# A change to a kernel

A Trainium2 kernel in raw Bass. Each change is traced through the code before it is run; then its result is given, and at the end why.

## The inputs

From the reference program:

~~~python
D_MODEL = 1024
BATCH = 1
SEQ = 256
DEPTH = 1
CHUNK = 64
EPS = 1e-6
N_BRANCH = 2
CONV_DIM = D_MODEL
CONV_WIDTH = 3
SSM_EXPAND = 2
D_SSM = SSM_EXPAND * D_MODEL
SSM_HEAD_DIM = 64
SSM_HEADS = D_SSM // SSM_HEAD_DIM
SSM_GROUPS = 8
SSM_STATE = 128
SSM_CONV_WIDTH = 4
SSM_CONV_DIM = D_SSM + 2 * SSM_GROUPS * SSM_STATE
DT_MIN = 1e-3
DT_MAX = 1e-1
D_FF = 4 * D_MODEL
N_MOD = 6
HEAD_DIM = 64
FOX_HEADS = 8
DIFF_HEADS = 4
FOX_WIDTH = FOX_HEADS * HEAD_DIM
DIFF_WIDTH = DIFF_HEADS * 2 * HEAD_DIM
MIX_WIDTH = FOX_WIDTH + DIFF_WIDTH
IN_WIDTH = 3 * FOX_WIDTH + FOX_HEADS + 3 * DIFF_WIDTH
D_FF_2 = ((8 * D_MODEL // 3 + 255) // 256) * 256
BLOCK_Q = 128
_drawn_inputs = setup_inputs
def setup_inputs(seed=0):
    out = dict(first_inputs(seed))
    for name, value in second_inputs(seed + 1).items():
        if name != "x":
            out[name + "_2"] = value
    return out
def setup_inputs(seed=0):
    import zlib
    import numpy as np
    out = dict(_drawn_inputs(seed))
    spreads = {}
    factors = {'ssm_conv_b': 8.0,
     'd_skip': 7.037,
     'ssm_norm_w': 3.275,
     'ln1_g_2': 8.0,
     'ln2_g_2': 8.0,
     'b_f_2': 8.0,
     'fox_qk_g_2': 8.0,
     'diff_qk_g_2': 8.0,
     'diff_lam_2': 3.197,
     'diff_norm_g_2': 26.428}
    for name, (base, spread) in spreads.items():
        noise = np.random.default_rng([zlib.crc32(name.encode()), seed]).standard_normal(out[name].shape)
        drawn = base * np.exp(spread * noise) if base else spread * noise
        out[name] = __import__('jax').numpy.asarray(drawn.astype(out[name].dtype))
    for name, factor in factors.items():
        out[name] = (out[name] * factor).astype(out[name].dtype)
    return out
~~~

## The kernel

This version passes the check below. Parts that the changes do not touch are left out, as marked.

~~~python
from contextlib import ExitStack
import numpy as np
import concourse.bass as bass
from concourse import mybir
F32 = mybir.dt.float32
F32R = mybir.dt.float32r
I32 = mybir.dt.int32
ALU = mybir.AluOpType
ACT = mybir.ActivationFunctionType
AX_X = mybir.AxisListType.X
P = 128
T = 256
TT = T // P
D = 1024
KB = D // P
CW = 256
NB = CW // P
DSSM = 2 * D
HEADS = 32
GROUPS = 8
HD = 64
DFF1 = 4 * D
# ... lines 23 to 26 left out
NRAW, NHL, NACC, NF = 3, 3, 3, 4
STAGGER = 448
C2_GAP = 4
NA0 = 2 * D // CW
U1, YC, YS, MG, U2, HID, U3, MX, U4, HID2 = 0, 8, 16, 32, 40, 48, 80, 88, 96, 104
class Step:
    def __init__(self, kind, j, part, kts, cols, act, kt0=0, k=0, nk=1):
        self.kind, self.j, self.part, self.kts, self.cols = kind, j, part, kts, cols
# ... lines 35 to 40 left out
        self.full = kts * cols == KB * CW
        self.tile = None
def plan():
    steps = []
    def add(kind, j, w, r0, rows, c0, cols, act, kt0=0, k=0, nk=1):
        steps.append(Step(kind, j, (w, r0, rows, c0, cols), rows // P, cols, act, kt0, k, nk))
    w_in = "w_in"
    GL, CB, CC, CX, Z, XBC = 0, 2 * D, 3 * D, 4 * D, 5 * D, 5 * D + DSSM
    DT = XBC + DSSM + 2 * GROUPS * P
    add("dt", 0, w_in, 0, D, DT, HEADS, U1)
    for j in range(16):
        add("xbc", j, w_in, 0, D, XBC + (2 * j + 16) % 32 * P, CW, U1)
    for j in range(4):
        add("cc", j, w_in, 0, D, CC + j * CW, CW, U1)
        add("cx", j, w_in, 0, D, CX + j * CW, CW, U1)
        add("cb", j, w_in, 0, D, CB + j * CW, CW, U1)
    def gated_conv(j):
        add("gc", j, w_in, 0, D, GL + j * CW, CW, U1)
        add("co", j, "w_conv_out", 0, D, j * CW, CW, YC)
    for j in range(2):
        gated_conv(j)
    for j in range(8):
        add("z", j, w_in, 0, D, Z + j * CW, CW, U1)
    for j in range(2, 4):
        gated_conv(j)
    for j in range(4):
        add("gs", j, w_in, 0, D, GL + D + j * CW, CW, U1)
        for k in range(2):
            add("so", j, "w_ssm_out", k * D, D, j * CW, CW, YS, k * KB, k, 2)
    for j in range(4):
        add("wo", j, "w_o", 0, D, j * CW, CW, MG)
    for j in range(DFF1 // CW):
        add("up", j, "w_up", 0, D, j * CW, CW, U2)
    for j in range(4):
        for k in range(4):
            add("dn", j, "w_down", k * D, D, j * CW, CW, HID, k * KB, k, 4)
    w2 = "w_in_2"
    for kind, j, c0 in (("dq", 0, 1544), ("dk", 0, 2056), ("dv", 0, 2568), ("fg", 0, 1536),
                        ("dq", 1, 1800), ("dk", 1, 2312), ("dv", 1, 2824),
                        ("fq", 0, 0), ("fk", 0, 512), ("fq", 1, 256), ("fk", 1, 768), ("fv", 0, 1024), ("fv", 1, 1280)):
        add(kind, j, w2, 0, D, c0, 8 if kind == "fg" else CW, U3)
    for j in range(4):
        add("o2", j, "w_out_2", 0, D, j * CW, CW, MX)
    for j in range(DFF2 // CW):
        add("gt", j, "w_gate_2", 0, D, j * CW, CW, U4)
        add("u2", j, "w_up_2", 0, D, j * CW, CW, U4)
    for j in range(4):
        for k, rows in enumerate((D, D, DFF2 - 2 * D)):
            add("d2", j, "w_down_2", k * D, rows, j * CW, CW, HID2, k * KB, k, 3)
    g = 0
    for s in steps:
# ... lines 92 to 97 left out
    for n, s in enumerate(steps):
        if s.kind in ("dt", "up", "dq", "gt") and s.j == 0:
            s.group = 3 if s.kind == "dt" else 2
            for m in range(1, s.group):
                steps[n + m].group = 0
    turn = 0
    spare = {}
    for n, s in enumerate(steps):
        if s.k:
            s.banks = steps[n - 1].banks
            continue
        s.banks = []
        for nb in range(NB):
# ... lines 111 to 116 left out
        if s.group == 3:
            spare[n + 1], spare[n + 2] = [None, "M0"], ["M1", "M2"]
# ... lines 119 to 121 left out
    for s in steps:
        s.tile = counts[s.full]
        counts[s.full] += 1
    return steps
def tile_rows(w, part, kts):
    name, r0, rows, c0, cols = part
    return w[name][0][r0:r0 + rows, c0:c0 + cols].reshape(kts, P, cols).transpose(1, 0, 2).reshape(P, kts * cols)
N_VEC = 3 * HEADS + 8 + 4 * HD
def param_rows(w):
    rows = np.zeros((3, P, P), np.float32)
    at = 0
    for name in ("ln1", "ln2", "b_ada", "b_ada_2"):
        v = w[name].reshape(-1, P)
# ... lines 135 to 137 left out
    for name in ("conv_w", "ssm_norm_w", "final_norm", "ln1_g_2", "ln2_g_2", "ssm_conv_b"):
        v = w[name].reshape(-1, P)
# ... lines 140 to 142 left out
        v = w[name][0]
        rows[1, at:at + 2, 0:HD] = v
        rows[1, at:at + 2, HD:P] = v
        at += 2
    rows[1, at:at + 1] = w["diff_norm_g_2"]
# ... lines 148 to 154 stand in the diff
    first = {}
    for n, s in enumerate(steps):
        first.setdefault((s.kind, s.j, s.k), n)
    start_of = {}
    for n, s in enumerate(steps):
        start_of.setdefault(s.kind, n)
    QK_ORDER = [(s.kind, s.j) for s in steps if s.kind in ("dq", "dk", "fq", "fk")]
# ... lines 162 to 164 left out
    NCOL = 12 * KB - NB * NA0
    C2COL = 48 - NB * NA0
# ... lines 167 to 171 left out
    def col_ready(c):
        return col_step[c - NB * NA0 - 1] + 2
# ... lines 174 to 180 left out
    stream = [("ada", 0), ("ada", 1), ("ada", 2), ("step", 0), ("step", 1), ("ada", 3), ("ada", 4), ("step", 2)]\
        + [("ada", n) for n in range(5, NA0)]
    for n in range(3, NS):
# ... lines 184 to 186 left out
    with ExitStack() as ctx, ExitStack() as programs:
        def sb(name, shape, dt=F32, stack=ctx):
            return stack.enter_context(nc.sbuf_tensor(name, shape, dt))
# ... lines 190 to 195 left out
        S = Sems()
        raw = sb("raw", [P, NRAW, KB, CW])
        w_hi = sb("w_hi", [P, NHL, KB, CW], F32R)
        w_lo = sb("w_lo", [P, NHL, KB, CW], F32R)
# ... lines 200 to 202 left out
        arena = ExitStack()
        xs = sb("xs", [P, 16, T], F32, arena)
        bct = sb("bct", [P, 16, T], F32, arena)
        xdt = sb("xdt", [P, TT, DSSM], F32, arena)
        ych = sb("ych", [P, KB, T], F32R, arena)
        ycl = sb("ycl", [P, KB, T], F32R, arena)
        mc = sb("mc", [P, KB, T], F32, arena)
        arena.close()
        arena = ExitStack()
        sb("skip_xs", [P, 16, T], F32, arena)
        ysh = sb("ysh", [P, 16, T], F32R, arena)
        ysl = sb("ysl", [P, 16, T], F32R, arena)
        arena.close()
        arena = ExitStack()
        hidh = sb("hidh", [P, 32, T], F32R, arena)
        hidl = sb("hidl", [P, 32, T], F32R, arena)
        arena.close()
        arena = ExitStack()
        qk = sb("qk", [P, 16, T], F32, arena)
        v = sb("v", [P, TT, D], F32, arena)
        mxh = sb("mxh", [P, KB, T], F32R, arena)
        mxl = sb("mxl", [P, KB, T], F32R, arena)
# ... lines 225 to 234 stand in the diff
        gain = sb("gain", [P, 5, KB])
        small = sb("small", [P, 16])
        ident = sb("ident", [P, P])
        ones = sb("ones", [P, P])
        blk64 = sb("blk64", [P, P])
# ... lines 240 to 258 left out
        arena = ExitStack()
        cum_t = sb("cum_t", [P, 3 * P], F32R, arena)
        arena.close()
        maps = sb("maps", [P, 3 * 2 * 3 * P])
        seg, ex, sc = (maps[:, i * 6 * P:(i + 1) * 6 * P].rearrange("p (a b) -> p a b", b=3 * P) for i in range(3))
        colw = sb("colw", [P, 2, D])
# ... lines 265 to 275 left out
        dt_sb = sb("dt_sb", [P, TT, HEADS])
        dta = sb("dta", [P, TT, 2 * HEADS])
        nac = sb("nac", [P, TT, HEADS])
        hb = par_all[:, 3 * P:3 * P + 3 * HEADS].rearrange("p (a b) -> p a b", b=HEADS)
# ... lines 280 to 285 stand in the diff
        acc = [ctx.enter_context(nc.psum_tensor(f"acc{i}", [P, 512], F32)) for i in range(NACC)]
        M0, M1, M2, M3, M4 = (ctx.enter_context(nc.psum_tensor(f"m{i}", [P, 512], F32)) for i in range(5))
        BANK = {f"acc{i}": b for i, b in enumerate(acc)} | {"M0": M0, "M1": M1, "M2": M2}
        ln_cols, ada_b = par[:, 0, 0:16], par[:, 0, 16:112]
# ... lines 290 to 292 left out
        SH = [mod[:, 0:8], mod[:, 24:32], None, mod[:, 48:56], mod[:, 72:80]]
        SCL = [mod[:, 8:16], mod[:, 32:40], None, mod[:, 56:64], mod[:, 80:88]]
        GATE = [mod[:, 16:24], mod[:, 40:48], mod[:, 64:72], mod[:, 88:96]]
# ... lines 296 to 298 left out
        def dest(i):
            for base, hi, lo, n0 in ((HID2, hidh, hidl, 0), (U4, uh, ul, 0), (MX, mxh, mxl, None), (U3, uh, ul, 0),
                                     (HID, hidh, hidl, 0), (U2, uh, ul, 0), (MG, ych, ycl, 0), (YS, ysh, ysl, 0),
                                     (YC, ych, ycl, 0), (U1, uh, ul, 0)):
                if i >= base:
                    b = i - base
                    if n0 is None:
                        b = (b + 4) % 8
                    return hi[:, b, :], lo[:, b, :]
        def operands(base):
# ... lines 309 to 318 stand in the diff
                return "qk_raw", NB * QK_ORDER.index((s.kind, s.j)) + nb + 1
            return {
                "dt": ("dt_z", nb + 1), "fg": ("fg_z", nb + 1), "xbc": ("conv_done", i + 1), "cc": ("cc_out", i + 1),
                "cx": ("cx_in", i + 1), "cb": ("f_ready", YC + i + 1), "gc": ("gate", i + 1), "gs": ("gate", 9 + i),
# ... lines 323 to 346 left out
        def split_late(n):
            return I0 <= n < start_of["o2"]
# ... lines 349 to 351 left out
        for s_ in steps:
            unfinished.append(unfinished[-1] + (not s_.last))
        def wait_step(eng, n):
            if steps[n].last:
                eng.wait_ge(S("acc_ready"), steps[n].g + NB)
            else:
                eng.wait_ge(S("part_done"), unfinished[n + 1])
        block = programs.enter_context(nc.Block())
        @block.sync
# ... lines 361 to 366 stand in the diff
                    if n == C2COL:
                        sp.wait_ge(S("col_sum"), n)
                        sp.dma_start(cact[:, :], a["c_rows"][1:2, :].to_broadcast([P, D])).then_inc(S("c2_in"), 16)
                    if n >= 2:
                        sp.wait_ge(S("col_sum"), n - 1)
                    sp.dma_start(colw[:, n % 2, :], a["ada_cols"][n]).then_inc(S(f"col_in{n % 2}"), 16)
                    continue
# ... lines 374 to 387 stand in the diff
            sp.wait_ge(S("out_done"), 16 * KB)
        @block.gpsimd
        def _(pool):
            pool.memset(ident[:, :], 0.0).then_inc(S("pc"), 1)
            pool.memset(ones[:, :], 1.0).then_inc(S("pc"), 1)
            pool.memset(blk64[:, :], 0.0).then_inc(S("pc"), 1)
            pool.memset(tri[:, :], 1.0).then_inc(S("pc"), 1)
            pool.memset(mask_st[:, :], 0.0).then_inc(S("pc"), 1)
            pool.memset(mask_ts[:, :], 0.0).then_inc(S("pc"), 1)
            pool.memset(eps[:, 0:1], EPS).then_inc(S("pc"), 1)
            pool.memset(stg[:, :, 0:3], 0.0).then_inc(S("pc"), 1)
            distf = ex[:, 0, :]
            disti = ex[:, 1, :].bitcast(I32)
            pool.iota(disti[:, 0:P], pattern=[[1, P]], base=0, channel_multiplier=-1).then_inc(S("pc"), 1)
            pool.iota(disti[:, P:3 * P], pattern=[[1, T]], base=-P, channel_multiplier=-1).then_inc(S("pc"), 1)
            pool.wait_ge(S("pc"), 10)
            pool.affine_select(out=ident[:, :], in_=ident[:, :], compare_op=ALU.not_equal, fill=1.0, base=0,
                               pattern=[[-1, P]], channel_multiplier=1).then_inc(S("pc"), 1)
            for i, o in enumerate((0, HD)):
                pool.wait_ge(S("pc"), 11 + i)
                pool.memset(blk64[o:o + HD, o:o + HD], 1.0).then_inc(S("pc"), 1)
            pool.wait_ge(S("pc"), 13)
            pool.affine_select(out=tri[:, :], in_=tri[:, :], compare_op=ALU.is_ge, fill=0.0, base=0,
                               pattern=[[1, T]], channel_multiplier=-1).then_inc(S("pc"), 1)
            pool.affine_select(out=mask_st[:, :], in_=mask_st[:, :], compare_op=ALU.is_ge, fill=NEG, base=0,
                               pattern=[[1, P]], channel_multiplier=-1).then_inc(S("pc"), 1)
            pool.tensor_copy(distf, disti).then_inc(S("pc"), 1)
            pool.wait_ge(S("pc"), 16)
            for dst, src in ((mask_ts, mask_ts[:, :]), (dist_ts, distf)):
                pool.affine_select(out=dst[:, 0:P], in_=src[:, 0:P], compare_op=ALU.is_ge, fill=NEG, base=0,
                                   pattern=[[-1, P]], channel_multiplier=1).then_inc(S("pc"), 1)
                pool.affine_select(out=dst[:, P:3 * P], in_=src[:, P:3 * P], compare_op=ALU.is_ge, fill=NEG, base=P,
                                   pattern=[[-1, T]], channel_multiplier=1).then_inc(S("pc"), 1)
            pool.memset(eps[:, 1:2], EPS * EPS).then_inc(S("pc"), 1)
            pool.tensor_copy(mask_r[:, :], mask_st[:, :]).then_inc(S("pc"), 1)
            pool.tensor_copy(ident_r[:, :], ident[:, :]).then_inc(S("pc"), 1)
            pool.memset(eps_ones[:, :], EPS).then_inc(S("pc"), 1)
            pool.wait_ge(S("pc"), 24)
            none = ident[2 * HEADS:P, 0:1]
            pool.tensor_copy(pick[2 * HEADS:P, :], none.to_broadcast([P - 2 * HEADS, HEADS])).then_inc(S("pc"), 1)
            pool.wait_ge(S("pc"), 25)
            pool.tensor_copy(cum_t[2 * HEADS:P, :], none.to_broadcast([P - 2 * HEADS, 3 * P])).then_inc(S("pc"), 1)
            for i, o in enumerate((0, HEADS)):
                pool.wait_ge(S("pc"), 26 + i)
                pool.tensor_copy(pick[o:o + HEADS, :], ident[o:o + HEADS, o:o + HEADS]).then_inc(S("pc"), 1)
            pool.wait_ge(S("pc"), N_CONST)
# ... lines 434 to 445 left out
            def lo_part(i):
                hi, lo = dest(i)
                pool.wait_ge(S("act_hi"), i + 1)
                pool.tensor_tensor(lo, fr[:, i % NF, :], hi.bitcast(F32), ALU.subtract).then_inc(S("act_lo"), 1)
# ... lines 450 to 467 left out
            for n in range(NS):
                s = steps[n]
# ... lines 470 to 511 left out
                if s.kind == "u2":
                    for nb in range(NB):
                        lo_part(HID2 + NB * s.j + nb)
        @block.scalar
        def _(act):
# ... lines 517 to 525 stand in the diff
                x = fr[:, i % NF, :]
                act.wait_ge(S("f_ready"), i + 1)
                if shift is None:
                    act.activation(hi, x, ACT.Copy).then_inc(S("act_hi"), 1)
                else:
                    act.activation(hi, x, ACT.Identity, bias=shift)
                    act.activation(x, x, ACT.Identity, bias=shift).then_inc(S("act_hi"), 1)
            def x_square(n, b):
                if n == 0:
                    act.wait_ge(S("x_in"), 16)
                else:
                    act.wait_ge(S("x_ready"), KB * (n - 1) + b + 1)
                for x in range(2 if n == 2 else 1):
# ... lines 539 to 542 left out
                    if x:
                        ins = act.activation(sq[:, k % 4, :], xT[:, b, :], ACT.Square, scale=final_w[:, b:b + 1])
                    else:
                        ins = act.activation(sq[:, k % 4, :], xT[:, b, :], ACT.Square)
# ... lines 547 to 549 left out
            def inverse_root(dst, sums, n, done):
                link(act.activation(dst, sums, ACT.Ln, bias=eps[:, 0:1], scale=1.0 / n))
                act.activation(dst, dst, ACT.Exp, scale=-0.5).then_inc(S(done), 1)
            def x_root(n):
                act.wait_ge(S("xsum_done"), SUMS[n])
                if n == 2:
                    link(act.activation(M3[:, 0:T], M3[:, T:2 * T], ACT.Ln, bias=eps[:, 1:2], scale=1.0 / D))
                    act.activation(M3[:, 0:T], M3[:, 0:T], ACT.Exp, scale=-0.5).then_inc(S("xroot"), 1)
                    inverse_root(sq[:, 0, :], M4[:, 0:T], D, "xroot")
                else:
                    inverse_root(M3[:, 0:T], M4[:, 0:T], D, "xroot")
# ... lines 561 to 568 left out
                ins.then_inc(S("act_chain"), 1)
                act.wait_ge(S("act_chain"), chain[0])
            def log1p_exp_parts(w, z, k):
                act.wait_ge(S(("dt_z", "fg_z")[k]), NB)
                link(act.activation(w[:, 0, :], z, ACT.Abs))
# ... lines 574 to 584 stand in the diff
            x_root(0)
            act.activation(nega[:, :], hb[:, 1, :], ACT.Exp).then_inc(S("nega"), 1)
            act.wait_ge(S("lam_dots"), 1)
# ... lines 588 to 597 stand in the diff
                    b, e = m % 2, EX[m % 4]
                    act.wait_ge(S("mx_done"), m + 1)
                    if m >= 4:
                        act.wait_ge(S("tr_done"), product_with(m - 4) + 1)
                    act.activation(e[:, 0:P], seg[:, b, 0:P], ACT.Exp, bias=nmx[:, b, 0:1],
                                   accum_out=rs[:, m % 4, 0:1])
                    act.activation(e[:, P:3 * P], seg[:, b, P:3 * P], ACT.Exp, bias=nmx[:, b, 1:2],
                                   accum_out=rs[:, m % 4, 1:2]).then_inc(S("ex_done"), 1)
                c = product_of(m - 2)
                if c is not None:
# ... lines 608 to 610 left out
                    act.activation(sc[:, c % 2, :], M3[:, 0:3 * P], ACT.Copy).then_inc(S("pt_done"), 1)
# ... lines 612 to 622 left out
                    hi_part(MX + 4 + (c - 4) // 2)
                c = product_of(m - 6)
                if c is not None and c < 4:
                    hi_part(MX + c)
            jq = 0
# ... lines 628 to 634 stand in the diff
                if n == C2_AT:
                    act.wait_ge(S("c2_in"), 16)
                    act.activation(cact[:, :], cact[:, :], ACT.Silu).then_inc(S("cact"), 1)
                zs = n - Z0
                if 1 <= zs < 9:
# ... lines 640 to 651 left out
                for nb in range(NB):
# ... lines 653 to 660 left out
                    if s.kind == "xbc":
# ... lines 662 to 665 left out
                        act.activation(cv[:, i % 2, :], ps, ACT.Identity, bias=ssm_b[:, fb:fb + 1],
                                       scale=ssm_w[:, 96 + fb:97 + fb]).then_inc(S("cv_init"), 1)
                    if s.kind == "cc":
                        if s.j:
                            act.wait_ge(S("cx_in"), NB * (s.j - 1) + nb + 1)
                        act.activation(cct[:, nb, :], ps, ACT.Copy).then_inc(free, 1)
# ... lines 672 to 678 left out
                    if s.kind == "z":
# ... lines 680 to 684 left out
                        act.activation(gt[:, nb, :], ps, ACT.Silu).then_inc(free, 1)
# ... lines 686 to 690 left out
                    if s.kind == "gt":
# ... lines 692 to 694 left out
                        act.activation(gt[:, nb, :], ps, ACT.Silu).then_inc(free, 1)
                    if s.kind in ("dq", "dk", "fq", "fk"):
# ... lines 697 to 700 left out
                        act.activation(qk[:, b, :], ps, ACT.Copy).then_inc(free, 1)
                    if s.kind in ("fv", "dv"):
                        o = (4 * (s.kind == "dv")) * P + s.j * CW
                        act.activation(v[:, nb, o:o + CW], ps, ACT.Copy).then_inc(free, 1)
                    prev = steps[n - 1].kind if n else ""
                    if nb == 0 and prev in ("dq", "dk", "fq", "fk"):
# ... lines 707 to 710 left out
                        act.activation(qs[:, :], M0[:, 0:8], ACT.Copy).then_inc(S("qsum_read"), 1)
                        act.wait_ge(S("qsum_read"), jq)
                        inverse_root(qr[:, :], qs[:, :], HD, "qroot")
                    if X0 <= n and NB * (n - X0) + nb - 1 in range(32):
# ... lines 715 to 718 left out
                        act.activation(dst, cv[:, i % 2, :], ACT.Silu).then_inc(S("silu_done"), 1)
# ... lines 720 to 728 left out
                    if 0 <= q < HEADS:
                        if q % 4 == 0:
                            g = q // 4
                            act.wait_ge(S("scores"), g + 1)
                            if g == 0:
                                act.wait_ge(S("pc"), N_CONST)
                            if g >= 2:
                                act.wait_ge(S("mul_done"), 4 * (g - 1))
                            act.activation(sc[:, g % 2, :], M3[:, 0:3 * P], ACT.Copy).then_inc(S("sc_done"), 1)
# ... lines 738 to 742 left out
                        bank = (M1, M2)[q % 2]
                        act.activation(EXS[q % 4][:, 0:T], bank[:, 0:T], ACT.Exp, bias=nac[:, 0, q:q + 1])
                        act.activation(EXS[q % 4][:, T:T + P], bank[:, T:T + P], ACT.Exp, bias=nac[:, 1, q:q + 1])\
                           .then_inc(S("exp_done"), 1)
                    if (n, nb) in tick_at:
# ... lines 748 to 753 stand in the diff
                if n == SOFT_AT:
                    log1p_exp_parts(dtr[:, 1:6, :], dtr[:, 0, :], 0)
                if s.kind == "fg":
                    log1p_exp_parts(dtr[:, 1:6, 0:16], dtr[:, 0, 0:16], 1)
                for b in z_blocks(zs):
# ... lines 759 to 766 left out
                if s.kind == "o2" and s.j == 3:
                    x_norm(4)
        @block.tensor
        def _(pe):
            free = {}
# ... lines 772 to 778 stand in the diff
                if n == 0:
                    for i in range(KB):
                        pe.wait_ge(S("xsq"), i + 1)
                        pe.matmul(M4[:, 0:T], ones[:, :], sq[:, i % 4, :], start=(i == 0), stop=(i == KB - 1))\
                          .then_inc(S("xsum_done"), 1)
                else:
                    last = sq[:, square_at(n, KB - 1) % 4, :]
                    pe.wait_ge(S("sq_added"), added_at(n, KB - 2) + 1)
                    pe.matmul(M4[:, 0:T], ones[:, :], rt[:, 0, :], start=True, stop=False)
                    if n == 2:
                        last_w = sq[:, square_at(n, KB - 1, 1) % 4, :]
                        pe.wait_ge(S("sq_added"), added_at(n, KB - 2, 1) + 1)
                        pe.matmul(M3[:, T:2 * T], ones[:, :], rt[:, 1, :], start=True, stop=False)
# ... lines 792 to 794 left out
                        pe.matmul(M4[:, 0:T], ones[:, :], last, start=False, stop=True)
                        pe.wait_ge(S("xsq"), square_at(n, KB - 1, 1) + 1)
                        pe.matmul(M3[:, T:2 * T], ones[:, :], last_w, start=False, stop=True).then_inc(S("xsum_done"), 1)
                    else:
                        pe.wait_ge(S("xsq"), square_at(n, KB - 1) + 1)
                        pe.matmul(M4[:, 0:T], ones[:, :], last, start=False, stop=True).then_inc(S("xsum_done"), 1)
                free["M4"] = ("xroot", ROOT[n] + (n == 2))
                free["M3"] = ("f_ready", NORM_U[3 if n == 2 else n] + KB)
# ... lines 803 to 810 stand in the diff
                out_ = BANK[s.banks[nb]]
                if nb == 0 and i == 0:
                    pe.wait_ge(S("lo_ready"), n + 1)
                if s.k == 0 and i == 0:
                    take(s.banks[nb])
                    free[s.banks[nb]] = drained(s, nb)
                kt = (4, 5, 6, 7, 0, 1, 2, 3)[i] if s.act == MX else i
                need = s.act + s.kt0 + i + 1
                if need > seen[0]:
# ... lines 820 to 826 stand in the diff
                    pairs = ((x_hi, wh), (x_hi, wl), (x_lo, wh))
                else:
                    o = out_[:, 0:T]
                    wh, wl = wh[:, nb * P:(nb + 1) * P], wl[:, nb * P:(nb + 1) * P]
                    pairs = ((wh, x_hi), (wh, x_lo), (wl, x_hi))
                for j, (l, r) in enumerate(pairs):
                    ins = pe.matmul(o, l, r, start=(s.k == 0 and i == 0 and not j),
                                    stop=(s.last and i == s.kts - 1 and j == 2))
                if i == s.kts - 1:
# ... lines 836 to 839 left out
            def products(n, nb):
                size = steps[n].group
                if size == 1:
                    for i in range(steps[n].kts):
                        product_part(n, nb, i)
                if size > 1 and nb == 0:
                    early = 4 if size == 3 else 0
                    order = [(m, b, i) for i in range(early) for m in range(n, n + 2) for b in range(NB)]
# ... lines 848 to 853 stand in the diff
                if q % 4 == 0 and q < HEADS:
                    g = q // 4
                    if g == 0:
                        pe.wait_ge(S("silu_done"), 32)
# ... lines 858 to 862 left out
                if q < HEADS:
                    bank = (M1, M2)[q % 2]
# ... lines 865 to 874 left out
                if 0 <= h < HEADS and h % 2:
                    pe.wait_ge(S("mul_done"), h + 1)
                    take("M4")
                    pair = ((h - 1, 0), (h, HD))
                    for w, o in pair:
                        pe.matmul(M4[o:o + HD, 0:T], xdt[:, 0, w * HD:(w + 1) * HD], EXS[w % 4][:, 0:T], start=True,
                                  stop=False)
                    for w, o in pair:
                        pe.matmul(M4[o:o + HD, P:T], xdt[:, 1, w * HD:(w + 1) * HD], EXS[w % 4][:, T:T + P], start=False,
                                  stop=True).then_inc(S("y_done"), 1)
                    free["M4"] = ("yadd_done", h // 2 + 1)
            def x_transpose(i):
                bank = ("M3", "M4")[i % 2]
                pe.wait_ge(S("silu_done"), 16 + i + 1)
                take(bank)
                b = (M3, M4)[i % 2]
# ... lines 891 to 894 left out
            def z_spread(g):
                take("M4")
                pe.wait_ge(S("zroot"), g // 4 + 1)
                for t in range(TT):
                    ins = pe.matmul(M4[:, t * P:(t + 1) * P], zr[:, g, t:t + 1].to_broadcast([P, P]), ident[:, :], start=True, stop=True)
                ins.then_inc(S("zbc_done"), 1)
                free["M4"] = ("f_ready", YS + NB * (g + 1))
            def attn_tick(m):
                if m < 16:
                    bank = (M1, M2)[m % 2]
# ... lines 905 to 937 left out
                if c is not None:
# ... lines 939 to 945 left out
                    if c < 4 or c % 2 == 0:
                        take("M4")
                    pe.matmul(M4[o:o + n_, 0:T], v[:, 0, lo_:lo_ + n_], pt[:, 0:T], start=True, stop=False)
                    pe.matmul(M4[o:o + n_, P:T], v[:, 1, lo_:lo_ + n_], pt[:, T:T + P], start=False, stop=True)\
                      .then_inc(S("pv_done"), 1)
                    if c < 4:
                        free["M4"] = ("o_copied", c + 1)
                    elif c % 2:
                        free["M4"] = ("f_ready", MX + 4 + (c - 4) // 2 + 1)
                c = product_of(m - 5)
                if c is not None and c < 4:
                    pe.wait_ge(S("osq"), c + 1)
                    take("M0")
                    pe.matmul(M0[:, 0:T], ones[:, :], sq[:, 0, :], start=True, stop=True).then_inc(S("osum"), 1)
                    free["M0"] = ("oroot", c + 1)
            jq = 0
            for n in range(NS):
                s = steps[n]
                for nb in range(NB):
                    products(n, nb)
                    if n == SOFT_AT + 2 and nb == 0:
                        pe.wait_ge(S("dta_done"), 1)
                        take("M3")
                        for t in range(TT):
                            o = M3[:, t * HEADS:(t + 1) * HEADS]
                            if t:
                                pe.matmul(o, ones[:, :], dta[:, 0, 0:HEADS], start=True, stop=False)
# ... lines 973 to 985 left out
                    if nb == 0 and n and steps[n - 1].kind in ("dq", "dk", "fq", "fk"):
# ... lines 987 to 996 left out
                    if nb == 1 and n and steps[n - 1].kind in ("dq", "dk", "fq", "fk"):
# ... lines 998 to 1009 left out
                    if s.kind == "fq" and s.j == 0 and nb == 1:
                        pe.wait_ge(S("nlf_done"), 1)
                        take("M0")
                        for t in range(TT):
                            o = M0[:, t * 8:(t + 1) * 8]
                            if t:
                                pe.matmul(o, ones[:, :], nlf[:, 0, :], start=True, stop=False)
# ... lines 1017 to 1020 left out
                if 1 <= zs < 9:
# ... lines 1022 to 1024 left out
                    for t in range(TT):
                        c = TT * (zs - 1) + t
                        for i in range(NB):
                            ins = pe.matmul(M3[:, c:c + 1], sq[:, 2 * (zs % 2) + i, t * P:(t + 1) * P], ones[:, 0:1],
# ... lines 1029 to 1031 left out
                if s.kind == "wo" and s.j == 3:
                    x_sum(1)
                    keep_busy(7)
                if s.kind == "dn" and s.j == 3 and s.last:
                    x_sum(2)
                    keep_busy(7)
# ... lines 1038 to 1040 left out
                if s.kind == "o2" and s.j == 3:
                    x_sum(4)
                    keep_busy(7)
        @block.vector
        def _(dve):
            chain = [0]
            def link(ins):
                chain[0] += 1
                ins.then_inc(S("dve_chain"), 1)
                dve.wait_ge(S("dve_chain"), chain[0])
# ... lines 1051 to 1057 stand in the diff
                    dve.wait_ge(S("act_lo"), i - NF + 1)
                return fr[:, i % NF, :]
            def make_gain(n):
                link(dve.scalar_tensor_tensor(gain[:, n, :], SCL[n], 1.0, LN[n], ALU.add, ALU.mult))
            def x_norm(n):
                dve.wait_ge(S("xroot"), ROOT[n])
                m = 3 if n == 2 else n
                for b in range(KB):
                    i = NORM_U[m] + b
                    f = f_slot(i)
                    ins = dve.scalar_tensor_tensor(f, xT[:, b, :], gain[:, m, b:b + 1], M3[:, 0:T], ALU.mult, ALU.mult)
# ... lines 1069 to 1072 left out
            def final_norm():
                dve.wait_ge(S("xroot"), ROOT[2] + 1)
                for b in range(KB):
                    dve.scalar_tensor_tensor(xT[:, b, :], xT[:, b, :], final_w[:, b:b + 1], sq[:, 0, :], ALU.mult,
# ... lines 1077 to 1085 left out
                dve.wait_ge(S("sp_ln"), k + 1)
                link(dve.tensor_tensor(w[:, 4, :], w[:, 4, :], w[:, 3, :], ALU.add))
                link(dve.tensor_scalar(w[:, 0, :], z, sign, 0.0, ALU.mult, ALU.max))
                link(dve.tensor_tensor(w[:, 4, :], w[:, 4, :], w[:, 0, :], ALU.add))
            def early_ada(n):
# ... lines 1091 to 1101 stand in the diff
            def early_u(n):
                if n == 0:
# ... lines 1104 to 1110 stand in the diff
            dve.tensor_reduce(small[:, 2:3], lamw[:, 0, :], AX_X, ALU.add)
            dve.tensor_reduce(small[:, 3:4], lamw[:, 2, :], AX_X, ALU.add).then_inc(S("lam_dots"), 1)
            link(dve.tensor_scalar(small[:, 6:7], qk_gain[:, 0:1], HD ** -0.5, None, ALU.mult))
            link(dve.tensor_scalar(small[:, 7:8], qk_gain[:, 2:3], HD ** -0.5, None, ALU.mult))
# ... lines 1115 to 1127 stand in the diff
            early_u(4)
            split_lo(2)
# ... lines 1130 to 1140 stand in the diff
                    dve.wait_ge(S("y_done"), 2 * p + 2)
                    dve.scalar_tensor_tensor(xs[:, p, :], xs[:, p, :], dsk[:, p:p + 1], M4[:, 0:T], ALU.mult,
                                             ALU.add).then_inc(S("yadd_done"), 1)
            def attn_tick(m):
                c = product_of(m - 6)
# ... lines 1146 to 1160 left out
                if m < 16:
                    b = m % 2
                    bank = (M1, M2)[b]
# ... lines 1164 to 1177 left out
                if c is not None and c < 4:
                    dve.wait_ge(S("pv_done"), c + 1)
                    dve.tensor_copy(cv[:, c % 2, :], M4[:, 0:T]).then_inc(S("o_copied"), 1)
                if c is not None and c >= 4 and c % 2:
                    dve.wait_ge(S("pv_done"), c + 1)
                    dve.tensor_copy(f_slot(MX + 4 + (c - 4) // 2), M4[:, 0:T]).then_inc(S("f_ready"), 1)
# ... lines 1184 to 1187 left out
            for n in range(NS):
                s = steps[n]
                if 3 <= n + 2 < NS and not split_late(n) and s.kind != "xbc":
                    split_lo(n + 2)
                if n == MOD1_AT:
                    dve.wait_ge(S("col_sum"), 40 - NB * NA0)
                    make_gain(1)
                if n == MOD2_AT:
                    dve.wait_ge(S("col_sum"), 48 - NB * NA0)
                if s.kind == "o2" and s.j == 0:
                    dve.wait_ge(S("col_sum"), 72 - NB * NA0)
                if s.kind == "d2" and s.j == 0 and s.k == 0:
                    dve.wait_ge(S("col_sum"), NCOL)
                for nb in range(NB):
# ... lines 1202 to 1211 left out
                    if s.kind == "xbc":
# ... lines 1213 to 1215 left out
                        for tap in (2, 1, 0):
                            o = 3 - tap
                            ins = dve.scalar_tensor_tensor(cv[:, i % 2, o:T], ps[:, 0:T - o],
                                                           ssm_w[:, 32 * tap + fb:32 * tap + fb + 1], cv[:, i % 2, o:T],
                                                           ALU.mult, ALU.add)
# ... lines 1221 to 1228 stand in the diff
                        dve.wait_ge(S("xs_t"), i + 1)
                        dve.tensor_tensor(xdt[:, :, i * P:(i + 1) * P].rearrange("p t (h d) -> p t h d", d=HD),
                                          (M3, M4)[i % 2][:, 0:T].rearrange("p (t h d) -> p t h d", t=TT, d=HD),
                                          dt_sb[:, :, 2 * i:2 * i + 2].unsqueeze(3).to_broadcast([P, TT, 2, HD]),
                                          ALU.mult).then_inc(S("xdt_done"), 1)
# ... lines 1234 to 1264 left out
                    for kind, gate in (("wo", 0), ("dn", 1), ("o2", 2), ("d2", 3)):
                        if s.kind == kind and s.last:
                            ready()
                            b = NB * s.j + nb
                            dve.scalar_tensor_tensor(xT[:, b, :], ps, GATE[gate][:, b:b + 1], xT[:, b, :], ALU.mult,
# ... lines 1270 to 1282 left out
                    prev = steps[n - 1] if n else None
# ... lines 1284 to 1306 left out
                    if split_late(n) and nb == LO_NB:
                        split_lo(n + 2)
# ... lines 1309 to 1329 left out
                for b in z_blocks(zs):
                    g = b // NB
                    dve.wait_ge(S("zbc_done"), g + 1)
                    dve.scalar_tensor_tensor(f_slot(YS + b), xs[:, b, :], norm_w[:, b:b + 1], M4[:, 0:T], ALU.mult,
                                             ALU.mult).then_inc(S("f_ready"), 1)
                for m in col_at.get(n - 1, ()):
                    c = NB * NA0 + m
                    if c == 48:
                        dve.wait_ge(S("cact"), 2)
                    dve.wait_ge(S(f"col_in{m % 2}"), 16 * (m // 2 + 1))
                    w = colw[:, m % 2, :]
                    dve.tensor_tensor_reduce(w, w, cact[:, :], 1.0, ada_b[:, c:c + 1], ALU.mult, ALU.add,
                                             mod[:, c:c + 1]).then_inc(S("col_sum"), 1)
                if s.kind == "wo" and s.j == 3:
                    x_norm(1)
                if s.kind == "dn" and s.j == 3 and s.last:
                    dve.wait_ge(S("col_sum"), 64 - NB * NA0)
# ... lines 1347 to 1353 left out
                if s.kind == "o2" and s.j == 3:
                    dve.wait_ge(S("col_sum"), 88 - NB * NA0)
                    make_gain(4)
                    x_norm(4)
def kernel(**inputs):
    import numpy as _np
# ... lines 1360 to 1363 left out
    w = {name: _np.asarray(x) for name, x in inputs.items()}
    steps = plan()
    ada = _np.concatenate([w["w_ada"][0].T, w["w_ada_2"][0].T], axis=0).reshape(12 * KB, P, D)
    laid = {
# ... lines 1368 to 1374 stand in the diff
    for s in steps:
        if not s.full:
            laid[f"rest{s.tile}"] = tile_rows(w, s.part, s.kts)
    arrays, args = {}, {}
    for name, x in laid.items():
        x = _np.ascontiguousarray(x)
# ... lines 1381 to 1385 left out
    return r.results[0]["out"].reshape(P, KB, T).transpose(2, 1, 0).reshape(1, T, D)
~~~

## The check

Each version is built for the chip and then run in the instruction-level simulator with its race detector on. The run must end, and the outputs must be finite and agree with the reference within bounds. A version can fail by a data race, a semaphore race, a deadlock, NaN or inf, wrong values, a read of memory that it has not written, or a refusal by the build. The simulator fills memory that was never written with NaN and refuses most reads of bytes that still belong to an earlier tile.

## Change 1, to the kernel above

~~~diff
--- before.py
+++ after.py
@@ -148,7 +148,8 @@
     rows[2] = w["ssm_conv_w"].reshape(P, P)
     cols = rows.transpose(2, 0, 1).reshape(P, 3 * P)
     vec = np.concatenate([w[name].reshape(-1) for name in ("dt_bias", "a_log", "d_skip", "b_f_2", "diff_lam_2")])
-    return np.concatenate([cols, np.broadcast_to(vec, (P, N_VEC))], axis=1)
+    c_col = w["c"].reshape(KB, P).T
+    return np.concatenate([cols, np.broadcast_to(vec, (P, N_VEC)), c_col], axis=1)
 def build(nc, a, out):
     steps = plan()
     NS = len(steps)
@@ -225,10 +226,13 @@
         arena.close()
         arena = ExitStack()
         ada_w = sb("ada_w", [P, NA0, NB, D], F32, arena)
+        dt_raw = sb("dt_raw", [P, KB, HEADS], F32, arena)
+        dt_hi = sb("dt_hi", [P, KB, HEADS], F32R, arena)
+        dt_lo = sb("dt_lo", [P, KB, HEADS], F32R, arena)
         arena.close()
         sb("arena", [P, 18, D])
         xT = sb("xT", [P, KB, T])
-        par_all = sb("par_all", [P, 3 * P + N_VEC])
+        par_all = sb("par_all", [P, 3 * P + N_VEC + KB])
         par = par_all[:, 0:3 * P].rearrange("p (a b) -> p a b", b=P)
         cact = sb("cact", [P, D])
         mod = sb("mod", [P, 96])
@@ -280,6 +284,7 @@
         nega = sb("nega", [P, HEADS])
         dsk = sb("dsk", [P, HEADS // 2])
         bf = par_all[:, 3 * P + 3 * HEADS:3 * P + 3 * HEADS + 8]
+        c_col = par_all[:, 3 * P + N_VEC:3 * P + N_VEC + KB]
         lamw = par_all[:, 3 * P + 3 * HEADS + 8:3 * P + N_VEC].rearrange("p (a b) -> p a b", b=HD)
         nlf = sb("nlf", [P, TT, 8])
         fcum = sb("fcum", [P, TT, 8])
@@ -309,10 +314,19 @@
             return {U1: (uh, ul), YC: (ych, ycl), YS: (ysh, ysl), MG: (ych, ycl), U2: (uh, ul), HID: (hidh, hidl),
                     U3: (uh, ul), MX: (mxh, mxl), U4: (uh, ul), HID2: (hidh, hidl)}[base]
         def raw_of(n):
-            return raw[:, n % NRAW, 0:steps[n].kts, 0:steps[n].cols]
+            if n == 0:
+                return dt_raw[:, :, :]
+            return raw[:, (n - 1) % NRAW, 0:steps[n].kts, 0:steps[n].cols]
+        def weights(n):
+            if n == 0:
+                return dt_hi[:, :, :], dt_lo[:, :, :]
+            return tuple(w[:, (n - 1) % NHL, 0:steps[n].kts, 0:steps[n].cols] for w in (w_hi, w_lo))
+        def raw_name(n):
+            return f"raw_in{(n - 1) % NRAW}" if n else "dt_in"
         def wait_raw(eng, n):
-            eng.wait_ge(S(f"raw_in{n % NRAW}"), 16 * (n // NRAW + 1))
+            eng.wait_ge(S(raw_name(n)), 16 * ((n - 1) // NRAW + 1) if n else 16)
         N_CONST = 28
+        N_FIRST = 7
         def drained(s, nb):
             i = NB * s.j + nb
             if s.kind in ("dq", "dk", "fq", "fk"):
@@ -361,6 +375,7 @@
         def _(sp):
             sp.dma_start(cact[:, :], a["c_rows"][0:1, :].to_broadcast([P, D])).then_inc(S("c_in"), 16)
             sp.dma_start(par_all[:, :], a["params"]).then_inc(S("par_in"), 16)
+            sp.dma_start(xT[:, :, :], a["x"].rearrange("p (k t) -> p k t", t=T)).then_inc(S("x_in"), 16)
             for item in stream:
                 kind, n = item
                 if kind == "col":
@@ -374,14 +389,12 @@
                 if kind == "ada":
                     sp.dma_start(ada_w[:, n, :, :], a["ada_tiles"][n].rearrange("p (b k) -> p b k", k=D))\
                       .then_inc(S(f"ada_in{n}"), 16)
-                    if n == 0:
-                        sp.dma_start(xT[:, :, :], a["x"].rearrange("p (k t) -> p k t", t=T)).then_inc(S("x_in"), 16)
                     continue
-                if n >= NRAW:
+                if n > NRAW:
                     sp.wait_ge(S("lo_ready"), n - NRAW + 1)
                 s = steps[n]
                 src = a["tiles"][s.tile] if s.full else a[f"rest{s.tile}"]
-                sp.dma_start(raw_of(n), src.rearrange("p (k c) -> p k c", c=s.cols)).then_inc(S(f"raw_in{n % NRAW}"), 16)
+                sp.dma_start(raw_of(n), src.rearrange("p (k c) -> p k c", c=s.cols)).then_inc(S(raw_name(n)), 16)
             for b in range(KB):
                 sp.wait_ge(S("x_ready"), 4 * KB + b + 1)
                 sp.dma_start(out[:, b * T:(b + 1) * T], xT[:, b, :]).then_inc(S("out_done"), 16)
@@ -517,9 +530,9 @@
             def split_hi(n):
                 s = steps[n]
                 wait_raw(act, n)
-                if n >= NHL:
+                if n > NHL:
                     wait_step(act, n - NHL)
-                act.activation(w_hi[:, n % NHL, 0:s.kts, 0:s.cols], raw_of(n), ACT.Copy)\
+                act.activation(weights(n)[0], raw_of(n), ACT.Copy)\
                    .then_inc(S("hi_ready"), 1)
             def hi_part(i, shift=None):
                 hi, _ = dest(i)
@@ -574,11 +587,12 @@
                 act.activation(w[:, 1, :], w[:, 0, :], ACT.Exp, scale=-1.0).then_inc(S("sp_e"), 1)
                 act.wait_ge(S("sp_w"), k + 1)
                 act.activation(w[:, 3, :], w[:, 2, :], ACT.Ln).then_inc(S("sp_ln"), 1)
-            act.wait_ge(S("pc"), N_CONST)
+            act.wait_ge(S("pc"), N_FIRST)
             act.activation(small[:, 9:10], eps[:, 0:1], ACT.Silu)
             act.wait_ge(S("par_in"), 16)
             act.wait_ge(S("c_in"), 16)
             act.activation(cact[:, :], cact[:, :], ACT.Silu).then_inc(S("cact"), 1)
+            act.activation(c_col, c_col, ACT.Silu).then_inc(S("c_col"), 1)
             log_exp_table()
             for i in range(KB):
                 x_square(0, i)
@@ -588,10 +602,14 @@
             act.activation(small[:, 4:6], small[:, 2:4], ACT.Exp).then_inc(S("lam_exp"), 1)
             split_hi(0)
             for b in range(KB):
-                if b == 1:
+                if b == 2:
                     split_hi(1)
-                if b == 3:
+                if b == 4:
                     split_hi(2)
+                act.wait_ge(S("shift_sum"), b + 1)
+                act.activation(mod[:, b:b + 1], M4[:, T + b:T + b + 1], ACT.Identity, bias=ada_b[:, b:b + 1])\
+                   .then_inc(S("shift_read"), 1)
+                act.wait_ge(S("shift_read"), b + 1)
                 hi_part(U1 + b, SH[0][:, b:b + 1])
             def attn_tick(m):
                 if m < 16:
@@ -628,7 +646,7 @@
             pending = []
             for n in range(NS):
                 s = steps[n]
-                if 3 <= n + 2 < NS and not split_late(n):
+                if 3 <= n + 2 < NS and not split_late(n) and n != 2:
                     split_hi(n + 2)
                 if (s.kind, s.j) in (("wo", 3), ("dn", 3), ("o2", 3)) and s.last:
                     log_exp_table()
@@ -748,6 +766,8 @@
                         attn_tick(tick_at[n, nb])
                     if split_late(n) and nb == 0:
                         split_hi(n + 2)
+                    if n == 1 and nb == 0:
+                        split_hi(4)
                     if n == SOFT_AT + 2 and nb == 0:
                         act.wait_ge(S("ac_done"), 1)
                         act.activation(cum_t[0:2 * HEADS, 0:T], M3[0:2 * HEADS, T:2 * T], ACT.Copy).then_inc(S("cum_hi"), 1)
@@ -772,7 +792,16 @@
             def take(bank):
                 if bank in free:
                     pe.wait_ge(S(free[bank][0]), free[bank][1])
-            pe.wait_ge(S("pc"), N_CONST)
+            def shift(n):
+                pe.wait_ge(S(f"ada_in{n}"), 16)
+                if n == 0:
+                    pe.wait_ge(S("c_col"), 1)
+                else:
+                    pe.wait_ge(S("shift_read"), n)
+                for kt in range(KB):
+                    ins = pe.matmul(M4[:, T + n:T + n + 1], ada_w[:, n, 0, kt * P:(kt + 1) * P], c_col[:, kt:kt + 1],
+                                    start=(kt == 0), stop=(kt == KB - 1))
+                ins.then_inc(S("shift_sum"), 1)
             def x_sum(n):
                 take("M4")
                 take("M3")
@@ -803,8 +832,13 @@
             def keep_busy(count):
                 for _ in range(count):
                     pe.matmul(M1[:, 0:T], ones[:, :], tri[:, :], start=True, stop=True)
+            pe.wait_ge(S("pc"), N_FIRST)
+            for _ in range(12):
+                pe.matmul(M1[:, 0:P], ones[:, :], ones[:, :], start=True, stop=True)
             x_sum(0)
-            keep_busy(7)
+            pe.wait_ge(S("xroot"), 1)
+            shift(0)
+            pe.wait_ge(S("pc"), N_CONST)
             def product_part(n, nb, i):
                 s = steps[n]
                 H, L = operands(s.act)
@@ -820,7 +854,7 @@
                     pe.wait_ge(S("act_lo"), need)
                     seen[0] = need
                 x_hi, x_lo = H[:, s.kt0 + kt, :], L[:, s.kt0 + kt, :]
-                wh, wl = w_hi[:, n % NHL, kt, 0:s.cols], w_lo[:, n % NHL, kt, 0:s.cols]
+                wh, wl = (w[:, kt, :] for w in weights(n))
                 if s.tokens_out:
                     o = out_[:, 0:s.cols]
                     x_hi, x_lo = x_hi[:, nb * P:(nb + 1) * P], x_lo[:, nb * P:(nb + 1) * P]
@@ -848,6 +882,8 @@
                     order += [(n + 2, b, i) for i in range(early) for b in range(NB)]
                     order += [(m, b, i) for i in range(early, KB) for m in range(n, n + size) for b in range(NB)]
                     for m, b, i in order:
+                        if size == 3 and m == b == 0 and i + 1 < KB:
+                            shift(i + 1)
                         product_part(m, b, i)
             seen = [0]
             def scan_slot(q):
@@ -1051,7 +1087,7 @@
             def split_lo(n):
                 s = steps[n]
                 dve.wait_ge(S("hi_ready"), n + 1)
-                hi, lo = (w[:, n % NHL, 0:s.kts, 0:s.cols] for w in (w_hi, w_lo))
+                hi, lo = weights(n)
                 dve.tensor_tensor(lo, raw_of(n), hi.bitcast(F32), ALU.subtract).then_inc(S("lo_ready"), 1)
             def f_slot(i):
                 if i >= NF:
@@ -1091,11 +1127,9 @@
                 dve.wait_ge(S(f"ada_in{n}"), 16)
                 if n == 0:
                     dve.wait_ge(S("cact"), 1)
-                for b in range(NB):
-                    w, c = ada_w[:, n, b, :], n + KB * b
-                    ins = dve.tensor_tensor_reduce(w, w, cact[:, :], 1.0, ada_b[:, c:c + 1], ALU.mult, ALU.add,
-                                                   mod[:, c:c + 1])
-                ins.then_inc(S("ada_sum"), 1)
+                w, c = ada_w[:, n, 1, :], n + KB
+                dve.tensor_tensor_reduce(w, w, cact[:, :], 1.0, ada_b[:, c:c + 1], ALU.mult, ALU.add,
+                                         mod[:, c:c + 1]).then_inc(S("ada_sum"), 1)
                 dve.wait_ge(S("ada_sum"), n + 1)
                 link(dve.scalar_tensor_tensor(gain[:, 0, n:n + 1], SCL[0][:, n:n + 1], 1.0, LN[0][:, n:n + 1], ALU.add,
                                               ALU.mult))
@@ -1104,7 +1138,6 @@
                     dve.wait_ge(S("xroot"), 1)
                 dve.scalar_tensor_tensor(f_slot(U1 + n), xT[:, n, :], gain[:, 0, n:n + 1], M3[:, 0:T], ALU.mult,
                                          ALU.mult).then_inc(S("f_ready"), 1)
-            dve.wait_ge(S("pc"), N_CONST)
             dve.wait_ge(S("par_in"), 16)
             link(dve.tensor_tensor(lamw[:, 0, :], lamw[:, 0, :], lamw[:, 1, :], ALU.mult))
             link(dve.tensor_tensor(lamw[:, 2, :], lamw[:, 2, :], lamw[:, 3, :], ALU.mult))
@@ -1115,13 +1148,14 @@
             link(dve.tensor_scalar(small[:, 8:9], dn_gain, 1.0 - LAM_INIT, None, ALU.mult))
             for half in range(2):
                 link(dve.tensor_copy(dsk[half * HD:(half + 1) * HD, :], hb[half * HD:(half + 1) * HD, 2, half:HEADS:2]))
-            for n in range(3):
-                early_ada(n)
+            early_ada(0)
+            early_ada(1)
             early_u(0)
+            early_u(1)
+            early_ada(2)
             split_lo(0)
-            early_u(1)
+            early_u(2)
             split_lo(1)
-            early_u(2)
             early_ada(3)
             early_u(3)
             early_ada(4)
@@ -1130,11 +1164,13 @@
             for n in range(5, NA0):
                 early_ada(n)
                 early_u(n)
+            dve.wait_ge(S("pc"), N_CONST)
             dve.wait_ge(S("lam_exp"), 1)
             link(dve.tensor_tensor(small[:, 1:2], small[:, 5:6], small[:, 4:5], ALU.subtract))
             link(dve.tensor_scalar(small[:, 0:1], small[:, 1:2], -LAM_INIT, None, ALU.add))
             dve.wait_ge(S("nega"), 1)
             link(dve.tensor_scalar(nega[:, :], nega[:, :], -1.0, None, ALU.mult))
+            split_lo(3)
             def yadd_slot(q):
                 if q >= 3 and q % 2:
                     p = (q - 3) // 2
@@ -1221,8 +1257,8 @@
                             if tap:
                                 link(ins)
                         ins.then_inc(free, 1)
-                        if nb == 0:
-                            split_lo(n + 2)
+                        if nb == 0 and n != 2:
+                            split_lo(4 if n == 1 else n + 2)
                     slot = NB * (n - X0) + nb
                     if 18 <= slot < 34:
                         i = slot - 18
@@ -1368,7 +1404,8 @@
         "params": param_rows(w),
         "x": w["x"][0].T.reshape(KB, P, T).transpose(1, 0, 2).reshape(P, KB * T),
         "c_rows": _np.concatenate([w["c"], w["c_2"]], axis=0),
-        "ada_tiles": ada[0:NB * NA0].reshape(NB, NA0, P, D).transpose(1, 2, 0, 3).reshape(NA0, P, NB * D),
+        "ada_tiles": _np.concatenate([w["w_ada"][0][:, 0:D].reshape(KB, P, NA0, P).transpose(2, 1, 0, 3).reshape(NA0, P, D),
+                                      ada[NA0:NB * NA0]], axis=2),
         "ada_cols": ada[NB * NA0:12 * KB],
         "tiles": _np.stack([tile_rows(w, s.part, s.kts) for s in steps if s.full]),
     }
~~~

### Trace

1. Hunks in order.
- `param_rows`: appends `c_col` [P, KB] to the params.
- Buffers: `dt_raw`, `dt_hi`, `dt_lo` after `ada_w` in the arena overlay; `par_all` grows by 8 columns; view `c_col`.
- `raw_of`, `weights`, `raw_name`, `wait_raw`: step 0 leaves the rings, the others use slot (n-1)%3; new semaphore `dt_in`; `N_FIRST = 7`.
- SP: x loads earlier; the ring wait becomes `n > NRAW`.
- ACT: `split_hi` indices; start wait 28 becomes 7; Silu of `c_col`; `shift_sum`/`shift_read` around a new write of `mod`; `split_hi(4)` moves into n=1.
- PE: `shift(n)` into M4[:, T+n]; warm-up in M1; `shift(i+1)` within the group-of-3 order.
- DVE: `split_lo` indices, `early_ada` halved, early order changed, `pc` wait later, `split_lo(3)` before the loop.
- Host: `ada_tiles` first half relaid.

2. Arithmetic of the shift. Host: `w_ada[0][:, 0:D].reshape(KB, P, NA0, P).transpose(2, 1, 0, 3)` gives [n, p, kt, m] = W[kt*128+p, n*128+m]. `c_col[p, kt]` is c[kt*128+p]. The matmul with stationary `ada_w[:, n, 0, kt*P:(kt+1)*P]` and one moving column sums over p and, through kt 0..7, over all of c. Output partition m is entry n*128+m, block n of `SH[0] = mod[:, 0:8]`; `ada_b[:, b]` is added by ACT. The scale half is `ada[NA0:NB*NA0]`, block 8+n, matching `c = n + KB` and `SCL[0] = mod[:, 8:16]`. Concatenation on axis 2 gives [8, P, 2048] for the `(b k)` view. Values agree.

3. Operand legality. Both `shift` operands are F32 in SBUF and the output is one fp32 column in PSUM; DVE does not write there. `dt_hi` is F32R written by ACT and `dt_lo` F32R written by DVE, like `w_hi` and `w_lo`. `weights(n)[kt]` for step 0 is [P, 32], used with `out_[:, 0:s.cols]`. `c_col` starts at column 384+360 = 744 and ends at 752, the new width; `lamw` still ends at 744. Legal.

4. Arena. `ada_w` is 8*2*1024*4 = 65536 bytes; three dt tensors of 1024 bytes end at 68608, within 18*1024*4 = 73728. Which overlay shares bytes 65536 on? `xs`, `bct`, `xdt` take 48 KiB, `ych` and `ycl` 16 KiB, so `mc` begins exactly there. Its producers come after the xbc steps, behind the accumulators PE fills after step 0. `xs` overlies `ada_w`, now read by PE too: the last `shift(7)` precedes product_part(0,0,6), while step 1's accumulator ends with i=7. The Trainium skill states that matmuls complete in program order, so `acc_ready` for the first convolution covers those reads. DVE's in-place scratch is half 1 of `ada_w`, PE reads half 0. No overlap in time.

5. M4. `x_sum(0)` writes columns 0:T; ACT reads them before `xroot`, and `pe.wait_ge(S("xroot"), 1)` stands before `shift(0)`. Can a `shift` write collide with ACT's read of the same bank? `shift(n)` waits `shift_read >= n`, incremented by the ACT read of column n-1; ACT waits `shift_sum >= b+1`. PE and ACT therefore alternate. `start` on a new column clears the bank's written bits, not data, per the Trainium skill, and all earlier columns have been read. The last read, b=7, precedes `act.wait_ge(S("shift_read"), 8)`, hi_part(7), Pool's `act_lo`, and PE's `act_lo` wait for i=7, so later M4 writers follow it although `free["M4"]` names only `xroot`. ACT's own wait on `shift_read` also protects its bias read of `mod`.

6. Does the interleaving block itself? PE: shift(0), then shift(1) before product_part(0,0,0).
- shift(1) needs ACT to have read column 0; ACT needs only shift_sum 1, after `split_hi(0)`.
- product_part(0,0,0) needs lo_ready 1: DVE runs ada 0, 1, u 0, 1, ada 2, `split_lo(0)`, none needing products.
- product_part(1,0,0) needs lo_ready 2: `split_lo(1)` needs hi_ready 2, which ACT gives at b==2 after hi_part(1), whose shift_sum 2 is issued.
- Middle: shift(4) is issued before (0,0,3). Step 2's early parts need lo_ready 3; `split_lo(2)` follows early_u(4), whose `f_slot` waits act_lo 1, and ACT's `split_hi(2)` at b==4 precedes its shift wait.
- Last: shift(7) before (0,0,6) needs read 7 of column 6, issued before (0,0,5). For i=7 the guard stops.
SP's `ada 3`, `ada 4` precede `step 2`, with no waits among them. The early phase ends.

7. Rings. Step 1, 2, 3 use slots 0, 1, 2; step 4 slot 0. SP at n=4 waits lo_ready 2, that is steps 0 and 1; step 3 does not wait, and its slot is fresh. `wait_raw`: step 3 waits 16 on raw_in2, step 4 waits 32 on raw_in0. `split_hi(4)` does wait_step(1), the earlier user of slot 0; a late n waits step n-3. Order of hi: 0, 1, 2, 3 (top of n=1), 4 (n=1, nb 0), none at n=2, 5 at n=3. Order of lo: 0, 1, 2, 3, 4 (n=1, nb 0), none at n=2, 5 at n=3. Counts match.

8. `split_lo(3)` now blocks DVE before its loop until ACT reaches n=1. Does ACT need DVE's loop n=0 first? No printed branch of ACT at a dt step waits on DVE, unless `SOFT_AT` were 0, which would put the `dt_z` wait before `split_hi(3)`. The value of `SOFT_AT` is left out; it is a separate name, where the fg twin is keyed on the kind, and nothing printed makes it 0. A second side: `step 3` follows possible `col` items in the stream, whose items from n=2 need `col_sum` from DVE's loop; lines 184 to 186 that place them are left out. Nothing printed shows two of them before step 3. At n=1, DVE's `split_lo(4)` needs hi_ready 5; ACT issues it after its nb=0 part, needing acc_ready, `cv`, the finished step 1 and 32 on raw_in0. That closes.

9. Reduced `pc` waits. The first seven Pool increments include `ident`, `ones` and `eps[:, 0:1]`; Pool completes an instruction when all eight cores signal. PE's warm-up and x_sum use `ones`; ACT's early roots use `eps[:, 0:1]`. PE waits 28 before products, DVE before its loop, and ACT again at `if g == 0:` before it writes `sc` or EXS. `eps[:, 1:2]` is read only in x_root(2), later. DVE's early lines read params, `xT`, M3 and `ada_w`, not constants. PE's M1 warm-up has no reader, and later M1 writes are PE's in order. Closed.

10. `c_col`: par_in is waited by ACT before the in-place Silu; PE waits `c_col` 1. `early_ada` keeps its own `cact` wait, and `ada_sum` reaches n+1 with one increment per call. x is still gated by `x_in`.

11. Weighing. The riskiest new access is PE's repeated M4 column beside ACT's reads, closed by `pe.wait_ge(S("shift_read"), n)`. The remaining doubt is the early `split_lo(3)` against unseen `SOFT_AT` and column placement, a possible deadlock that no printed line establishes. The forecast is that the version passes.

Verdict before the run: it passes the check (chance of passing: 82 in 100).

### Result

The version passed the check.

## Why change 1 passed

A near version deadlocked:

~~~text
DeadlockException: Deadlock detected!
simulate(): machine quiescent with 33 timeline(s) still parked — deadlock:
  core 0 I-11130: parked on SemWait { wait: SyncWait { sync_type: semaphore, id: 144, ant_name: Some("hi_ready"), wait_mode: sem_ge_imm, wait_value: Some(2), wait_reg: None }, receive_overhead_ns: 7 }
  core 0 I-1154: parked on SemWait { wait: SyncWait { sync_type: semaphore, id: 145, ant_name: Some("shift_sum"), wait_mode: sem_ge_imm, wait_value: Some(3), wait_reg: None }, receive_overhead_ns: 8 }
[cut]
~~~

From that version to this one:

~~~diff
--- before.py
+++ after.py
@@ -603,11 +603,11 @@
             split_hi(0)
             for b in range(KB):
-                act.wait_ge(S("shift_sum"), b + 1)
-                act.activation(mod[:, b:b + 1], M4[:, T + b:T + b + 1], ACT.Identity, bias=ada_b[:, b:b + 1])\
-                   .then_inc(S("shift_read"), 1)
                 if b == 2:
                     split_hi(1)
                 if b == 4:
                     split_hi(2)
+                act.wait_ge(S("shift_sum"), b + 1)
+                act.activation(mod[:, b:b + 1], M4[:, T + b:T + b + 1], ACT.Identity, bias=ada_b[:, b:b + 1])\
+                   .then_inc(S("shift_read"), 1)
                 act.wait_ge(S("shift_read"), b + 1)
                 hi_part(U1 + b, SH[0][:, b:b + 1])
~~~

The easiest place to break is the cycle between the shift columns and the weight splits, because PE issues its work in one fixed order. In the group of 3, `order` puts (0,0,0), (0,1,0), (1,0,0), (1,1,0) before (0,0,1), and `shift(i + 1)` stands only before parts with `m == b == 0`. So `shift(2)`, the third `shift_sum`, comes after `product_part(1, 0, 0)`. That part needs the second `lo_ready`, hence `split_lo(1)` on DVE, hence the second `hi_ready`, hence `split_hi(1)` on ACT.

Here ACT reaches `if b == 2: split_hi(1)` before waiting for `shift_sum` 3. The near version waits first. Its message shows I-11130 parked on `hi_ready` 2, likely `split_lo(1)`, and I-1154 parked on `shift_sum` 3, likely ACT at b = 2; PE would be the third party, but the cut message does not show it.

At b = 4 either order avoids this cycle: `shift(4)` precedes (0,0,3), and step 2's parts come after all early parts of steps 0 and 1. That order alone was not run.

The deciding rule comes from the code: an engine must not wait for a later result of PE before issuing what an earlier PE instruction needs.

On a chip. No chip run of this version is shown, and a pass in the simulator leaves that open.

The trace in hindsight. The forecast was right. Step 6 decided it: it follows `lo_ready` 2 through `split_lo(1)` to `hi_ready` 2 and places `split_hi(1)` after `hi_part(1)`, which needs no `shift_sum` beyond 2. It does not spell out that `shift(2)` comes behind (1,0,0). Step 11 ranks the M4 column as the riskiest access, while the near run shows the split order was the narrower spot. The recounted columns 744 to 752, 68608 arena bytes, and waits 16 and 32 hold. The pass settles, for the simulator, step 8's doubt over `split_lo(3)`, `SOFT_AT` and the `col` items, which rested on left-out lines. Step 4's account of the producers of `mc` also rested on lines not printed.

To carry over. When a small per-block handshake is threaded into an interleaved product order, list the PE instructions ahead of each shift and check that the engine waiting on that shift has already issued everything those instructions need.
